# A change to a kernel

A Trainium2 kernel in raw Bass. Each change is traced through the code before it is run; then its result is given, and at the end why.

## The inputs

From the reference program:

~~~python
D_MODEL = 1024
BATCH = 1
SEQ = 512
DEPTH = 1
D_MIX = D_MODEL
D_A = D_MIX // 2
D_B = D_MIX - D_A
HEAD_DIM = 64
N_GROUPS_A = D_A // HEAD_DIM
N_GROUPS_B = D_B // HEAD_DIM
K_SHORT = 3
K_CONFORMER = 31
K_FFN = 3
D_FF = 2816
D_IN = 3 * D_A + 2 * D_B
RMS_EPS = 1e-6
LN_EPS = 1e-5
DEPTH_2 = 2
CHUNK = 64
N_MIXERS = 2
RET_HEADS = 4
RET_DK = D_MODEL // RET_HEADS
RET_DV = 2 * RET_DK
RET_QK = RET_HEADS * RET_DK
RET_VW = RET_HEADS * RET_DV
ROPE_BASE = 10000.0
ATT_HEADS = 16
ATT_DH = D_MODEL // ATT_HEADS
PAST_CHUNKS = 8
BAND_PAST = PAST_CHUNKS * CHUNK
BAND = (PAST_CHUNKS + 1) * CHUNK
MAX_REL = 256
REL_TABLE = MAX_REL + CHUNK
D_FF_2 = 4 * D_MODEL
EPS = 1e-6
_drawn_inputs = setup_inputs
def setup_inputs(seed=0):
    out = dict(first_inputs(seed))
    for name, value in second_inputs(seed + 1).items():
        if name != "x":
            out[name + "_2"] = value
    return out
def setup_inputs(seed=0):
    import zlib
    import numpy as np
    out = dict(_drawn_inputs(seed))
    spreads = {}
    factors = {'ln_b_b': 4.739,
     'ret_gn_g_2': 13.802,
     'att_rel_bias_2': 64.0,
     'mlp_norm_g_2': 4.615,
     'att_w_in_2': 3.485,
     'att_w_out_2': 3.43}
    for name, (base, spread) in spreads.items():
        noise = np.random.default_rng([zlib.crc32(name.encode()), seed]).standard_normal(out[name].shape)
        drawn = base * np.exp(spread * noise) if base else spread * noise
        out[name] = __import__('jax').numpy.asarray(drawn.astype(out[name].dtype))
    for name, factor in factors.items():
        out[name] = (out[name] * factor).astype(out[name].dtype)
    return out
~~~

## The kernel

This version passes the check below. Parts that the changes do not touch are left out, as marked.

~~~python
from contextlib import ExitStack
import concourse.bass as bass
from concourse import mybir
import numpy as np
F32 = mybir.dt.float32
F32R = mybir.dt.float32r
ALU = mybir.AluOpType
ACT = mybir.ActivationFunctionType
P = 128
SEQ = 512
D = 1024
KT = D // P
ST = SEQ // P
HALF = 128
FF = 2816
D_A = 512
TAPS = 31
PADC = TAPS // 2
UPW = SEQ + 2 * PADC
RET_HEADS = 4
ATT_HEADS = 16
MLP_CHUNKS = 4
# ... lines 23 to 28 stand in the diff
_at = 0
for _name, _n in (("norm_mix_g", 8), ("conv_a_w", 12), ("conv_b_b", 4), ("ln_b_g", 4), ("ln_b_b", 4),
                  ("norm_ffn_g", 8), ("norm_final_g", 8), ("mix_norm_g_2", 16), ("ret_gn_g_2", 16),
                  ("mlp_norm_g_2", 16), ("final_norm_g_2", 8), ("conv_b_w", 124), ("conv_ffn_w", 66)):
    ROWS[_name] = (_at, _n)
    _at += _n
N_ROWS = _at
TENSOR_TAPS = 11
FIRST_TAP_UNIT = MIX_UNITS - TENSOR_TAPS
FIRST_TAP = [0, 0, TENSOR_TAPS, TENSOR_TAPS]
POOL_SQUARES = (5, 6, 7)
X_LOADS = 4
BY_KEY = [0, 640, 1024, 512]
BY_QUERY = [0, 1024, 128, 512]
PACKED = 1280
TURNED = ((4, 0, 512), (5, 512, 512), (6, 1024, 256))
SCORES = {0: (2, 0), 2: (2, 128), 3: (3, 0), 1: (2, 0)}
K4_ORDER = [0, 2, 1, 3, 4, 6, 5, 7]
NATURAL = list(range(KT))
class Count:
    def __init__(self):
        self.n, self.turn, self.per = 0, None, 0
    def value(self, off=0):
        return self.n + off if self.turn is None else self.turn * self.per + (self.n + off)
    def beyond(self, k):
        return self.turn is not None or self.n > k
class Counts:
    def __init__(self, engine, sems):
        self.engine = engine
        self.of = {s: Count() for s in sems}
        self.block, self.unit = Count(), Count()
        self.latest = None
    def made(self, sem, k=1):
        self.of[sem].n += k
        self.latest = sem
        return k
    def next(self, sem, k=1):
        self.of[sem].n += k
        return self.of[sem].value()
    def now(self, sem):
        return self.of[sem].value()
    def own(self):
        return self.latest, self.of[self.latest].value()
    def repeat(self, turns, body):
        every = [*self.of.values(), self.block, self.unit]
        before = [x.n for x in every]
        body(0)
        per = [x.n - b for x, b in zip(every, before)]
        if turns == 1:
            return
        with self.engine.Fori(1, turns) as i:
            for x, b, p in zip(every, before, per):
                x.n, x.per, x.turn = b, p, i
            body(i)
        for x, b, p in zip(every, before, per):
            assert x.n - b == p
            x.n, x.turn = b + turns * p, None
def build(nc, phases, x_in, w_in, w_out, w_gate, w_up, w_down, ret_w_in, ret_w_out, att_w_in,
          att_w_out, w1, w2, rel_bias, params, consts, out):
    ident_c, cos_c, sin_c, decay_c = consts
    x_tiles = x_in.rearrange("(k p) s -> p k s", p=P)
    ctx = ExitStack()
    with ctx:
        def sb(name, shape, dt=F32):
            return ctx.enter_context(nc.sbuf_tensor(name, shape, dt))
        x = sb("x", [P, KT, SEQ])
        xh = sb("xh", [P, KT, SEQ], F32R)
        xl = sb("xl", [P, KT, SEQ], F32R)
        hh = sb("hid_hi", [P, KT, SEQ], F32R)
        hl = sb("hid_lo", [P, KT, SEQ], F32R)
        raw = sb("raw", [P, 2, 2048])
        wh = sb("w_hi", [P, 2, 2048], F32R)
        wl = sb("w_lo", [P, 2, 2048], F32R)
        qh = sb("q_hi", [P, 2, SEQ], F32R)
        ql = sb("q_lo", [P, 2, SEQ], F32R)
        kh = sb("k_hi", [P, 2, SEQ], F32R)
        kl = sb("k_lo", [P, 2, SEQ], F32R)
        avh = sb("att_v_hi", [P, ST, 256], F32R)
        avl = sb("att_v_lo", [P, ST, 256], F32R)
        pth = sb("probs_t_hi", [P, PACKED], F32R)
        ptl = sb("probs_t_lo", [P, PACKED], F32R)
        work = sb("work", [P, 8448])
        r_bc = sb("r_bc", [P, SEQ])
        ssq = sb("sum_of_squares", [P, SEQ])
        diag_rows = sb("diagonals", [P, SEQ])
        ident = sb("ident", [P, P])
        ones = sb("ones", [P, P])
        prm = sb("prm", [P, N_ROWS])
# ... lines 117 to 123 stand in the diff
        mv = cols[:, 24:32].rearrange("p (i c) -> p i c", c=2)
        mx, nmx, rs, rinv = (cols[:, 32 + 4 * k:36 + 4 * k] for k in range(4))
        bn = cols[:, 48:54]
        def part(at, *shape):
            n = int(np.prod(shape))
            v = work[:, at:at + n]
            return v if len(shape) == 1 else v.rearrange("p (a b) -> p a b", a=shape[0])
        upad, cacc, apad, gbuf, ybuf = (part(0, 4, UPW), part(2168, 4, SEQ), part(4216, 4, SEQ + 2),
                                        part(6272, 2, SEQ), part(7296, 2, SEQ))
        ln_squares = [apad[:, t, 0:SEQ] for t in range(4)]
        x_squares, ext = part(0, KT, SEQ), work[0:ATT_HEADS, 7296:7936]
        gpad, gconv, gact, hval = part(3072, 2, SEQ + 2), part(4100, 2, SEQ), part(5124, 2, SEQ), part(6148, 2, SEQ)
        cos, sin, decay = part(0, SEQ), part(512, SEQ), part(1024, RET_HEADS, SEQ)
        sg, o_sb, ptf = part(3072, 4, SEQ), part(5120, ST, SEQ), part(7168, PACKED)
        squares = part(5124, 4, SEQ)
        bias, probs = part(0, 4, SEQ), part(2048, 2, PACKED)
        def prow(name, r):
            at, n = ROWS[name]
            assert r < n if isinstance(r, int) else True
            if isinstance(r, int):
                return prm[:, at + r:at + r + 1]
            return prm[:, bass.ds(r + at, 1)]
        sems = []
        def sem(name):
            sems.append(ctx.enter_context(nc.semaphore(name)))
            return sems[-1]
        w_landed = [sem(f"w_landed{i}") for i in range(2)]
        bias_landed = [sem(f"bias_landed{i}") for i in range(4)]
        w_hi = sem("w_hi")
        w_lo = sem("w_lo")
        unit_done = sem("unit_done")
        unit_taken = sem("unit_taken")
        x_added = sem("x_added")
        x_ready = sem("x_ready")
        hid_ready = sem("hid_ready")
        hi_made = sem("hi_made")
        curve_made = sem("curve_made")
        to_hi = sem("to_hi")
        to_curve = sem("to_curve")
        stats_in = sem("stats_in")
        stats_done = sem("stats_done")
        turned = sem("turned")
        scores_done = sem("scores_done")
        mixed_done = sem("mixed_done")
        qk_ready = sem("qk_ready")
        pt_ready = sem("pt_ready")
        p_ready = sem("p_ready")
        s_taken = sem("s_taken")
        o_copied = sem("o_copied")
        dve_step = sem("dve_step")
        x_landed = [sem(f"x_landed{i}") for i in range(X_LOADS)]
        p_landed = sem("p_landed")
        c_landed = sem("c_landed")
        ext_landed = sem("ext_landed")
        ext_built = sem("ext_built")
        ext_stored = sem("ext_stored")
        tab_landed = sem("tab_landed")
        out_ready = sem("out_ready")
        out_stored = sem("out_stored")
        pool_squared = sem("pool_squared")
        ones_set = sem("ones_set")
        u_ready = sem("u_ready")
        taps_made = sem("taps_made")
        taps_done = sem("taps_done")
        conv_done = sem("conv_done")
        act_step = sem("act_step")
        turned_before_att = 4 * RET_HEADS if "ret" in phases else 0
        block = ctx.enter_context(nc.Block())
        n_blocks = sum({"mix": 14, "ffn": 34, "ret": 32, "mlp0": 32, "att": 16, "mlp1": 32}[f] for f in phases)
        def next_prep(f):
            k = phases.index(f) + 1
            if k == len(phases):
                return ("final", "final_norm_g_2", 0)
            return {"ffn": ("norm", "norm_ffn_g", 0), "ret": ("double", "mix_norm_g_2", 0),
                    "mlp0": ("norm", "mlp_norm_g_2", 0), "att": ("norm", "mix_norm_g_2", 8),
                    "mlp1": ("norm", "mlp_norm_g_2", 8)}[phases[k]]
        @block.sync
        def _(sp):
            c = Counts(sp, sems)
            def load(matrix, k0, nk, c0, width):
                slot = c.block.n % 2
                if c.block.beyond(1):
                    sp.wait_ge(w_lo, 2 * c.block.value(-1))
                dst = raw[:, slot, 0:nk * width].rearrange("p (k c) -> p k c", k=nk)
                rows = slice(k0, k0 + nk) if isinstance(k0, int) else bass.ds(k0, nk)
                wide = slice(c0, c0 + width) if isinstance(c0, int) else bass.ds(c0, width)
                src = matrix.rearrange("(k p) f -> p k f", p=P)[:, rows, wide]
                sp.dma_start(dst, src).then_inc(w_landed[slot], c.made(w_landed[slot], 16))
                c.block.n += 1
            def outs_k4(matrix, k0):
                for b in range(2):
                    load(matrix, k0, 4, 512 * b, 512)
            def outs_k8(matrix, k0, nk=KT):
                for b in range(4):
                    load(matrix, k0, nk, 256 * b, 256)
            for f in phases:
                if f == "mix":
                    for j in range(2):
                        load(w_in, 0, KT, 3 * D_A + 256 * j, 256)
                        if j == 0:
                            n = KT // X_LOADS
                            sp.dma_start(x[:, 0:n, :], x_tiles[:, 0:n, :]).then_inc(x_landed[0], 16)
                        load(w_in, 0, KT, 4 * D_A + 256 * j, 256)
                    for c0 in (0, 2 * D_A, D_A):
                        for j in range(2):
                            load(w_in, 0, KT, c0 + 256 * j, 256)
                    outs_k4(w_out, 0)
                    outs_k4(w_out, 4)
                if f == "ffn":
                    def chunk(i, tiles=8):
                        for b in range(tiles // 2):
                            load(w_gate, 0, KT, i * 1024 + 256 * b, 256)
                            load(w_up, 0, KT, i * 1024 + 256 * b, 256)
                        outs_k8(w_down, i * 8, tiles)
                    c.repeat(2, chunk)
                    chunk(2, 6)
                if f == "ret":
                    def head(h):
                        load(ret_w_in, 0, KT, h * 256, 256)
                        load(ret_w_in, 0, KT, h * 256 + 1024, 256)
                        for c0 in (2048, 2304, 4096, 4352):
                            load(ret_w_in, 0, KT, h * 512 + c0, 256)
                        outs_k4(ret_w_out, h * 4)
                    c.repeat(RET_HEADS, head)
                if f == "att":
                    def group(g):
                        for c0 in (0, 1024, 2048):
                            load(att_w_in, 0, KT, g * 256 + c0, 256)
# ... lines 252 to 257 left out
                if f in ("mlp0", "mlp1"):
                    m = int(f[-1])
                    def chunk(i, m=m):
                        for b in range(4):
                            load(w1[m], 0, KT, i * 1024 + 256 * b, 256)
                        outs_k8(w2[m], i * 8)
                    c.repeat(MLP_CHUNKS, chunk)
# ... lines 265 to 270 left out
        def _(pool):
            c = Counts(pool, sems)
            nc.gpsimd.memset(ones[:, :], 1.0).then_inc(ones_set, 1)
            def pair(i, first=False):
                for slot in range(2):
                    for half in range(2):
                        if first and (slot, half) == (1, 0):
# ... lines 278 to 286 left out
            pair(0, first=True)
            c.repeat(n_blocks // 2 - 1, pair)
        @block.tensor
        def _(pe):
            c = Counts(pe, sems)
            banks = [4]
            def product(o, a, b, first, last):
                nc.tensor.matmul(o, a[0], b[0], start=first, stop=False, skip_group_check=True)
# ... lines 295 to 313 left out
            def unit4(rhs, k0, ready=None, fresh=False, bank0=None):
# ... lines 315 to 318 left out
                for m, k in [(m, k) for tiles in ((0, 1, 2), (3,)) for m in range(2) for k in tiles]:
# ... lines 320 to 358 left out
            def unit_pair(rhs, nk=KT, order=None, ready=None, fresh=False, across=False, between=None):
                order = order or list(range(nk))
                late = nk // 2
                for part in (order[:-late], order[-late:]):
                    for n in range(2):
                        if between and n and part[0] != order[0]:
                            between()
                        first = part[0] == order[0]
                        if first:
# ... lines 368 to 379 left out
                        if not first:
# ... lines 381 to 387 left out
            for f in phases:
# ... lines 389 to 417 left out
                if f == "ffn":
                    def chunk(i, tiles=8, first=False):
                        if first:
                            first_units(order)
                        for _ in range(4 if first else 0, 2 * tiles):
                            unit8(X)
                        unit_pair(H, tiles, ready=hid_ready)
                        for _ in range(6):
                            unit8(H, tiles)
                    chunk(0, first=True)
                    chunk(1)
                    chunk(2, 6)
                    order = NATURAL
                if f == "ret":
                    def head(h, first=False):
                        if first:
# ... lines 434 to 437 left out
                        for n in range(3):
                            unit_v(X)
                            if first and n == 0:
# ... lines 441 to 476 left out
                if f in ("mlp0", "mlp1"):
                    def chunk(i, first=False):
                        if first:
                            first_units(order)
                        for _ in range(4 if first else 0, 8):
                            unit8(X)
                        unit_pair(H, ready=hid_ready)
                        for _ in range(6):
                            unit8(H)
                    chunk(0, True)
                    c.repeat(MLP_CHUNKS - 1, chunk)
                    order = NATURAL
                if f == "att":
# ... lines 490 to 495 left out
                    def scores(h, tiles):
                        if h % 2 == 0 and 0 in tiles:
                            pe.wait_ge(qk_ready, c.next(qk_ready, 2))
                        t, rows = h % 4 // 2, slice(64 * (h % 2), 64 * (h % 2) + 64)
                        for i in tiles:
# ... lines 501 to 506 left out
                            mm = product(ps[:, bank, at:at + n], [v[rows, t, P * i:P * (i + 1)] for v in (qh, ql)],
                                         [v[rows, t, 0:n] for v in (kh, kl)], True, True)
# ... lines 509 to 544 left out
                    for h in range(1, ATT_HEADS):
                        s, last_group = h % 4, h >= ATT_HEADS - 4
# ... lines 547 to 560 left out
                        if h + 1 < ATT_HEADS:
# ... lines 562 to 565 left out
                        if h + 1 < ATT_HEADS:
# ... lines 567 to 569 left out
                    mix(ATT_HEADS - 1)
                    banks[0] = 4
                    pe.wait_ge(hid_ready, c.next(hid_ready, 1))
                    unit4(H, 4, fresh=True)
                    for _ in range(3):
                        unit4(H, 4)
                    order = K4_ORDER
            stats()
            spread()
        @block.scalar
        def _(act):
            c = Counts(act, sems)
            act.dma_start(prm[:, :], params).then_inc(p_landed, 16)
            for i in range(X_LOADS):
                n = KT // X_LOADS
                if i:
                    act.dma_start(x[:, n * i:n * (i + 1), :], x_tiles[:, n * i:n * (i + 1), :]).then_inc(x_landed[i], 16)
            act.dma_start(ident[:, :], ident_c).then_inc(c_landed, 16)
            act.dma_start(ext[:, 255:575], rel_bias).then_inc(ext_landed, 16)
            def convert(n=1):
                for _ in range(n):
                    place = c.of[w_hi]
                    halves = place.n
                    if place.turn is None and halves >= 2 * n_blocks:
                        return
                    slot, half = halves // 2 % 2, halves % 2
                    act.wait_ge(w_landed[slot], place.value(-(halves % 4)) * 4 + 16)
                    cut = (slice(None), slot, slice(None), slice(HALF * half, HALF * (half + 1)))
                    view = [t[:, :, :].rearrange("p s (k c) -> p s k c", c=256)[cut] for t in (wh, raw)]
                    nc.scalar.activation(view[0], view[1], ACT.Copy).then_inc(w_hi, c.made(w_hi))
            def after_unit():
                act.wait_ge(unit_done, c.next(unit_done))
                c.unit.n += 1
                convert()
            def make_root():
                act.wait_ge(to_curve, c.next(to_curve))
                nc.scalar.activation(root, ms, ACT.Sqrt).then_inc(curve_made, c.made(curve_made))
            def hi_of(dst, src):
                act.wait_ge(to_hi, c.next(to_hi))
                nc.scalar.activation(dst, src, ACT.Copy).then_inc(hi_made, c.made(hi_made))
            def prep(d, place, kind, name, row):
                act.wait_ge(x_added, c.next(x_added))
                if kind == "norm":
                    nc.scalar.activation(xh[:, d, :], x[:, d, :], ACT.Copy, scale=prow(name, row + d)).then_inc(hi_made, c.made(hi_made))
                nc.scalar.activation(squares[:, 2 * (place % 2), :], x[:, d, :], ACT.Square).then_inc(curve_made, c.made(curve_made))
                if kind == "norm":
                    return
                act.wait_ge(curve_made, c.now(curve_made))
                if kind == "final":
                    nc.scalar.activation(x[:, d, :], x[:, d, :], ACT.Copy, scale=prow(name, row + d)).then_inc(hi_made, c.made(hi_made))
                    return
                nc.scalar.activation(x[:, d, :], x[:, d, :], ACT.Copy, scale=prow("norm_final_g", d)).then_inc(act_step, c.made(act_step))
                act.wait_ge(act_step, c.now(act_step))
                nc.scalar.activation(xh[:, d, :], x[:, d, :], ACT.Copy, scale=prow(name, row + d)).then_inc(hi_made, c.made(hi_made))
                nc.scalar.activation(squares[:, 2 * (place % 2) + 1, :], x[:, d, :], ACT.Square).then_inc(curve_made, c.made(curve_made))
            def out_units8(prepare=None):
                for d in range(KT):
                    if prepare:
                        prep(d, d, *prepare)
                    after_unit()
            def out_units4(prepare=None):
                for n, d in enumerate(K4_ORDER):
                    if prepare:
                        prep(d, n, *prepare)
                    if n % 2:
                        after_unit()
            def taken():
                act.wait_ge(unit_taken, c.unit.value(1))
            def value_hi(dst, c0):
                act.wait_ge(unit_done, c.unit.value(1))
                u, half = c.unit.n, c.unit.n % 2
                for m in range(2):
                    s = 2 * half + m
                    last = nc.scalar.activation(dst[:, s, c0:c0 + 256], ps[:, u % banks[0], 256 * m:256 * (m + 1)],
                                                ACT.Copy, scale=rc[:, s:s + 1])
# ... lines 645 to 651 stand in the diff
            convert(1)
            act.wait_ge(p_landed, 16)
            for d in range(KT):
                act.wait_ge(x_landed[d * X_LOADS // KT], 16)
                nc.scalar.activation(xh[:, d, :], x[:, d, :], ACT.Copy, scale=prow("norm_mix_g", d)).then_inc(
                    hi_made, c.made(hi_made))
                if d == 1:
                    convert(1)
                for k in range(4) if d == 3 else range(4, POOL_SQUARES[0]) if d == KT - 1 else ():
# ... lines 661 to 669 stand in the diff
                    make_root()
                    for u in range(MIX_UNITS):
                        g = u - FIRST_TAP_UNIT + 2
                        if 0 <= g < TENSOR_TAPS:
                            for m in range(2):
                                last = nc.scalar.activation(tap_w[:, g % 4, m, :], ident[:, :], ACT.Copy,
                                                            scale=prow("conv_b_w", 4 * g + 2 + m))
                            last.then_inc(taps_made, c.made(taps_made))
                        after_unit()
                        if u in (3, 7):
                            for t in range(2):
                                act.wait_ge(unit_taken, c.unit.value(t - 1))
                                nc.scalar.activation(gbuf[:, t, :], gbuf[:, t, :], ACT.Sigmoid).then_inc(curve_made, c.made(curve_made))
                        if u >= 16:
                            hi_of(hh[:, u - 16, :], ybuf[:, u % 2, :])
                    after_unit()
                    for t in range(4):
                        act.wait_ge(to_curve, c.next(to_curve))
                        nc.scalar.activation(ln_squares[t], cacc[:, t, :], ACT.Square).then_inc(curve_made, c.made(curve_made))
                    after_unit()
                    make_root()
                    after_unit()
                    for t in range(4):
                        act.wait_ge(to_curve, c.next(to_curve))
                        nc.scalar.activation(cacc[:, t, :], cacc[:, t, :], ACT.Silu, scale=prow("ln_b_g", t),
                                                   bias=prow("ln_b_b", t)).then_inc(act_step, c.made(act_step))
                        act.wait_ge(*c.own())
                        nc.scalar.activation(hh[:, 4 + t, :], cacc[:, t, :], ACT.Copy).then_inc(hi_made, c.made(hi_made))
                    after_unit()
                    out_units4(nxt)
                if f == "ffn":
                    for dst, src in ((cos, cos_c), (sin, sin_c), (decay, decay_c)) if "ret" in phases else ():
                        act.dma_start(dst, src).then_inc(tab_landed, 16)
                    def chunk(i, tiles=8, prepare=None, first=False):
                        for b in range(tiles // 2):
                            ahead = first and b == 0
                            if ahead:
                                after_unit()
                                after_unit()
                            for t in range(2):
                                if not ahead:
                                    after_unit()
                                act.wait_ge(to_curve, c.next(to_curve))
                                nc.scalar.activation(gact[:, t, :], gconv[:, t, :], ACT.Silu).then_inc(curve_made, c.made(curve_made))
                            for t in range(2):
                                after_unit()
                                hi_of(hh[:, 2 * b + t, :], hval[:, t, :])
                        out_units8(prepare)
                    make_root()
                    chunk(0, first=True)
                    chunk(1)
                    chunk(2, 6, nxt)
                if f == "ret":
                    def head(h, prepare=None):
                        for dst in (qh, kh):
                            after_unit()
                            after_unit()
                            hi_of(dst[:, :, :], sg[:, 0:2, :])
                            if h == 0 and dst is qh:
                                make_root()
                        def v_unit(n):
                            value_hi(hh[:, 4:8, :], 256 * (n // 2))
                            act.wait_ge(unit_done, c.next(unit_done))
                            c.unit.n += 1
                            if n % 2:
                                convert(2)
                        for n in range(3):
                            v_unit(n)
                        for j in range(ST):
                            act.wait_ge(to_hi, c.next(to_hi))
                            cut = slice(BY_KEY[j], BY_KEY[j] + SEQ - P * j)
                            nc.scalar.activation(pth[:, cut], ptf[:, cut], ACT.Copy).then_inc(hi_made, c.made(hi_made))
                        v_unit(3)
                        def gate(j):
                            taken()
                            nc.scalar.activation(sg[:, j, :], sg[:, j, :], ACT.Silu).then_inc(curve_made, c.made(curve_made))
                            after_unit()
                        after_unit()
                        for i in range(ST):
                            act.wait_ge(mixed_done, c.next(mixed_done))
                            nc.scalar.activation(o_sb[:, i, :], ps[:, 6 + i % 2, :], ACT.Copy).then_inc(o_copied, c.made(o_copied))
                        act.wait_ge(unit_taken, c.unit.value(0))
                        nc.scalar.activation(sg[:, 0, :], sg[:, 0, :], ACT.Silu).then_inc(curve_made, c.made(curve_made))
                        make_root()
                        gate(1)
                        gate(2)
                        for j in range(3):
                            hi_of(hh[:, j, :], sg[:, j, :])
                        gate(3)
                        hi_of(hh[:, 3, :], sg[:, 3, :])
                        out_units4(prepare)
                    make_root()
                    head(0)
                    head(1)
                    head(2)
                    head(3, nxt)
                if f in ("mlp0", "mlp1"):
                    if f == "mlp0" and "att" in phases:
                        act.wait_ge(ext_stored, 16)
                        for h in range(4):
                            load_bias(h)
                    def chunk(i, prepare=None, first=False):
                        for u in range(8):
                            for _ in range((2, 0, 1, 1, 1, 1, 1, 1)[u] if first else 1):
                                after_unit()
                            hi_of(hh[:, u, :], hval[:, u % 2, :])
                        out_units8(prepare)
                    make_root()
                    chunk(0, first=True)
                    chunk(1)
                    chunk(2)
                    chunk(MLP_CHUNKS - 1, nxt)
                if f == "att":
                    banks[0] = 2
                    make_root()
                    def qk_done(n):
                        act.wait_ge(unit_done, c.next(unit_done))
                        c.unit.n += 1
                        convert((1, 0, 2, 1)[n])
                    def qk_hi(n, later=0):
                        act.wait_ge(unit_taken, c.unit.value(-later))
                        dst = (qh, kh)[n % 2]
                        nc.scalar.activation(dst[:, n // 2, :], hval[:, n % 2, :], ACT.Copy).then_inc(hi_made, c.made(hi_made))
                    def qk_unit(n):
                        qk_hi(n, -1)
                        qk_done(n)
                    def v_unit(n):
                        value_hi(avh, 0)
                        act.wait_ge(unit_done, c.next(unit_done))
                        c.unit.n += 1
                        if n:
                            convert(2)
                    def exps(h):
                        act.wait_ge(to_curve, c.next(to_curve))
                        for i in range(ST):
                            cut = slice(BY_QUERY[i], BY_QUERY[i] + P * (i + 1))
                            last = nc.scalar.activation(probs[:, h % 2, cut], probs[:, h % 2, cut], ACT.Exp,
                                                        bias=nmx[:, i:i + 1], accum_out=rs[:, i:i + 1])
                        last.then_inc(curve_made, c.made(curve_made))
                        if h + 4 < ATT_HEADS:
                            load_bias(h + 4)
                    def probs_hi():
                        for bank, at, n in TURNED:
                            act.wait_ge(turned, c.next(turned))
                            nc.scalar.activation(pth[:, at:at + n], ps[:, bank, 0:n], ACT.Copy).then_inc(hi_made, c.made(hi_made))
                    def mixed_hi(h):
                        rows = slice(64 * (h % 2), 64 * (h % 2) + 64)
                        act.wait_ge(mixed_done, c.next(mixed_done))
                        nc.scalar.activation(hh[rows, h // 2, :], ps[rows, 7, :], ACT.Copy).then_inc(hi_made, c.made(hi_made))
                    qk_done(0)
                    qk_done(1)
                    qk_hi(0, 1)
                    qk_hi(1)
                    for n in (2, 3):
                        qk_done(n)
                        qk_hi(n)
                    c.of[turned].n = turned_before_att
                    v_unit(0)
                    exps(0)
                    v_unit(1)
                    probs_hi()
                    exps(1)
                    for h in range(1, ATT_HEADS):
                        s, last_group = h % 4, h >= ATT_HEADS - 4
                        if s == 0:
                            qk_unit(3)
                            mixed_hi(h - 1)
                            v_unit(0)
                            probs_hi()
                            exps(h + 1)
                            v_unit(1)
# ... lines 841 to 846 left out
                        if h + 1 < ATT_HEADS:
# ... lines 848 to 850 left out
                    mixed_hi(ATT_HEADS - 1)
# ... lines 852 to 855 left out
        def _(dve):
# ... lines 857 to 894 left out
            def start_sums(prepare, signal):
                if prepare[0] == "double":
                    V.memset(r_bc[:, :], 0.0).then_inc(dve_step, c.made(dve_step))
                V.memset(ssq[:, :], 0.0).then_inc(signal, c.made(signal))
            def next_input(d, place, prepare, signal, last):
                kind, name, row = prepare
# ... lines 901 to 913 left out
            def finish_tile(order, n, prepare, signal):
                if n == 0:
                    start_sums(prepare, signal)
                else:
                    next_input(order[n - 1], n - 1, prepare, signal, False)
                if n == KT - 1:
                    next_input(order[n], n, prepare, dve_step, True)
            def out_units8(prepare=None):
                for d in range(KT):
                    dve.wait_ge(unit_done, c.next(unit_done))
                    signal = x_added if prepare else unit_taken
                    V.tensor_tensor(x[:, d, :], x[:, d, :], bank(), ALU.add).then_inc(signal, c.made(signal))
                    if prepare:
                        finish_tile(NATURAL, d, prepare, unit_taken)
                    c.unit.n += 1
            def out_units4(prepare=None, between=None):
                for n, d in enumerate(K4_ORDER):
# ... lines 931 to 934 left out
                    signal = x_added if prepare else ends
                    V.tensor_tensor(x[:, d, :], x[:, d, :], ps[:, 2 * half + m, :], ALU.add).then_inc(signal, c.made(signal))
                    if prepare:
                        finish_tile(K4_ORDER, n, prepare, ends)
# ... lines 939 to 954 left out
            for first in (0, 4):
                for d in range(first, first + 4):
                    dve.wait_ge(x_landed[d * X_LOADS // KT], 16)
                    input_lo(d, "norm_mix_g", 0)
                for d in range(first, first + 4):
# ... lines 960 to 969 left out
            V.tensor_copy(ext[:, 0:255], ext[:, 255:256].to_broadcast([ATT_HEADS, 255])).then_inc(dve_step, c.made(dve_step))
            V.memset(ext[:, 575:640], 0.0).then_inc(ext_built, c.made(ext_built))
# ... lines 972 to 976 left out
            for f in phases:
                nxt = next_prep(f)
                if f == "mix":
                    factor()
                    conv_at = list(FIRST_TAP)
                    def conv(pair, taps):
                        for _ in range(taps):
                            for t in (2 * pair, 2 * pair + 1):
# ... lines 985 to 988 left out
                                first, last = k == FIRST_TAP[t], k == TAPS - 1
                                dve.wait_ge(dve_step, c.of[dve_step].n - (0 if first or last else 1))
                                src, w = upad[:, t, k:k + SEQ], prow("conv_b_w", 4 * k + t)
                                signal = conv_done if last and t < 2 else dve_step
                                if first:
# ... lines 994 to 1027 left out
                    dve.wait_ge(ext_stored, 16)
# ... lines 1029 to 1049 left out
                    tiles = [cacc[:, t, :] for t in range(4)]
                    def layer_norm(n):
                        if n == 0:
                            dve.wait_ge(stats_done, c.next(stats_done))
                            dve.wait_ge(*c.own())
                            for t in tiles:
# ... lines 1056 to 1069 left out
                        if n == 2:
                            for t in tiles:
                                V.tensor_tensor(t, t, ps[:, 5, :], ALU.mult).then_inc(to_curve, c.made(to_curve))
                            for t in range(4):
                                hid_lo(4 + t, tiles[t])
                    out_units4(between=layer_norm)
                    out_units4(nxt)
                if f == "ffn":
                    V.memset(gpad[:, :, 0:1], 0.0).then_inc(dve_step, c.made(dve_step))
                    V.memset(gpad[:, :, SEQ + 1:SEQ + 2], 0.0).then_inc(dve_step, c.made(dve_step))
                    def chunk(i, tiles=8, prepare=None):
                        for b in range(tiles // 2):
                            for t in range(2):
                                w = [prow("conv_ffn_w", (FF // P) * k + 8 * i + 2 * b + t) for k in range(3)]
                                scaled(gpad[:, t, 1:1 + SEQ])
                                dve.wait_ge(*c.own())
                                g = gconv[:, t, :]
                                V.tensor_scalar(g, gpad[:, t, 0:SEQ], w[0], None, ALU.mult).then_inc(dve_step, c.made(dve_step))
                                dve.wait_ge(dve_step, c.now(dve_step))
                                V.scalar_tensor_tensor(g, gpad[:, t, 1:1 + SEQ], w[1], g, ALU.mult, ALU.add).then_inc(dve_step, c.made(dve_step))
                                dve.wait_ge(dve_step, c.now(dve_step))
                                V.scalar_tensor_tensor(g, gpad[:, t, 2:2 + SEQ], w[2], g, ALU.mult, ALU.add).then_inc(to_curve, c.made(to_curve))
                                if b and not t:
                                    hid_lo(2 * b - 1, hval[:, 1, :])
                            for t in range(2):
                                scaled(hval[:, t, :])
                                dve.wait_ge(*c.own())
                                dve.wait_ge(curve_made, c.next(curve_made))
                                V.tensor_tensor(hval[:, t, :], hval[:, t, :], gact[:, t, :], ALU.mult).then_inc(to_hi, c.made(to_hi))
                                if t:
                                    hid_lo(2 * b, hval[:, 0, :])
                        hid_lo(tiles - 1, hval[:, 1, :])
                        out_units8(prepare)
                    factor()
                    chunk(0)
                    chunk(1)
                    chunk(2, 6, nxt)
                if f == "ret":
# ... lines 1108 to 1145 left out
                    def head(h, prepare=None, first=False):
                        rope(qh, ql)
                        if first:
# ... lines 1149 to 1151 left out
                        rope(kh, kl, take_r1=first)
# ... lines 1153 to 1156 left out
                        for j in range(ST):
# ... lines 1158 to 1160 left out
                            dec = decay[:, h, 0:n] if isinstance(h, int) else \
                                decay[:, bass.ds(h, 1), 0:n].rearrange("p a b -> p (a b)")
# ... lines 1163 to 1196 left out
                        if first:
# ... lines 1198 to 1200 left out
                        out_units4(prepare)
# ... lines 1202 to 1224 left out
                    head(0, first=True)
# ... lines 1226 to 1228 left out
                if f in ("mlp0", "mlp1"):
                    if f == "mlp0" and "att" in phases:
                        V.memset(bias[0:64, :, 448:512], MASKED).then_inc(dve_step, c.made(dve_step))
                    def chunk(i, prepare=None):
                        for u in range(8):
                            dve.wait_ge(unit_done, c.next(unit_done))
                            h = hval[:, u % 2, :]
                            dve.wait_ge(*c.own())
                            V.scalar_tensor_tensor(h, bank(), 0.0, r_bc[:, :], ALU.max, ALU.mult).then_inc(unit_taken, c.made(unit_taken))
                            dve.wait_ge(unit_taken, c.now(unit_taken))
                            c.unit.n += 1
                            V.tensor_tensor(h, h, h, ALU.mult).then_inc(to_hi, c.made(to_hi))
                            if u:
                                hid_lo(u - 1, hval[:, (u - 1) % 2, :])
                        hid_lo(KT - 1, hval[:, 1, :])
                        out_units8(prepare)
                    factor()
                    c.repeat(MLP_CHUNKS - 1, chunk)
                    chunk(MLP_CHUNKS - 1, nxt)
                if f == "att":
# ... lines 1249 to 1266 left out
                    def maxima(h, tiles=SCORES):
                        dve.wait_ge(bias_landed[h % 4], 32 * (h // 4 + 1))
                        for i in tiles:
# ... lines 1270 to 1273 left out
                            V.tensor_tensor_reduce(probs[:, h % 2, BY_QUERY[i]:BY_QUERY[i] + n], ps[:, bk, at:at + n],
                                                        bias[:, h % 4, SEQ - n:SEQ], 1.0, MASKED, ALU.add, ALU.max,
                                                        mx[:, i:i + 1]).then_inc(s_taken, c.made(s_taken))
                        if 1 not in tiles:
# ... lines 1278 to 1293 left out
                    def mixed_lo(h):
                        rows = slice(64 * (h % 2), 64 * (h % 2) + 64)
                        dve.wait_ge(hi_made, c.next(hi_made))
                        V.tensor_tensor(hl[rows, h // 2, :], ps[rows, 7, :], hh[rows, h // 2, :].bitcast(F32),
# ... lines 1298 to 1316 left out
                    for h in range(1, ATT_HEADS):
                        s, last_group = h % 4, h >= ATT_HEADS - 4
# ... lines 1319 to 1331 left out
                        if h + 1 < ATT_HEADS:
                            maxima(h + 1, (0, 2, 3))
                        mixed_lo(h - 1)
                        if h + 1 < ATT_HEADS:
                            maxima(h + 1, (1,))
                        probs_lo()
                        if h + 1 < ATT_HEADS:
                            normalise(h + 1)
                    out_narrow(3)
                    mixed_lo(ATT_HEADS - 1)
# ... lines 1342 to 1347 left out
PHASES = ["mix", "ffn", "ret", "mlp0", "att", "mlp1"]
# ... lines 1349 to 1361 left out
def program(nc, a, phases=PHASES):
    consts = [a["const_ident"], a["const_cos"], a["const_sin"], a["const_decay"]]
    build(nc, phases, a["x"], a["w_in"][0], a["w_out"][0], a["w_gate"][0], a["w_up"][0], a["w_down"][0],
# ... lines 1365 to 1374 left out
def kernel(**inputs):
# ... lines 1376 to 1379 left out
    for name, v in laid_out(inputs).items():
        arrays[f"in_{name}_dram"] = v
        tensors[name] = nc.dram_tensor(f"in_{name}_dram", v.shape, mybir.dt.from_np(v.dtype), kind="ExternalInput").ap()
    tensors["out"] = nc.dram_tensor("out_0_dram", (D, SEQ), F32, kind="ExternalOutput").ap()
# ... lines 1384 to 1386 left out
~~~

## The check

Each version is built for the chip and then run in the instruction-level simulator with its race detector on. The run must end, and the outputs must be finite and agree with the reference within bounds. A version can fail by a data race, a semaphore race, a deadlock, NaN or inf, wrong values, a read of memory that it has not written, or a refusal by the build. The simulator fills memory that was never written with NaN and refuses most reads of bytes that still belong to an earlier tile.

## Change 1, to the kernel above

~~~diff
--- before.py
+++ after.py
@@ -23,6 +23,7 @@
 EPS = 1e-6
 LN_EPS = 1e-5
 REL = 320
+EXT = 640
 MASKED = -3.0e38
 MIX_UNITS = 20
 ROWS = {}
@@ -117,7 +118,7 @@
         cols = sb("cols", [P, 64])
         tap_w = sb("tap_w", [P, 4, 2, P])
         ps = ctx.enter_context(nc.psum_tensor("ps", [P, 8, SEQ], F32))
-        bias_dram = nc.dram_tensor("bias_by_query", (ATT_HEADS, P, SEQ), F32).ap()
+        bias_rows = nc.dram_tensor("bias_rows", (ATT_HEADS, EXT), F32).ap()
         diag = diag_rows[:, :].rearrange("p (i c) -> p i c", i=ST)
         ms, root, rc, t4 = (cols[:, 4 * k:4 * k + 4] for k in range(4))
         ms2, r1c = cols[:, 16:20], cols[:, 20:24]
@@ -645,7 +646,8 @@
                 last.then_inc(hi_made, c.made(hi_made))
             def load_bias(h):
                 for p0, n in ((0, 448), (64, SEQ)):
-                    act.dma_start(bias[p0:p0 + 64, h % 4, 0:n], bias_dram[h, p0:p0 + 64, 0:n]).then_inc(bias_landed[h % 4], 16)
+                    skewed = bass.AP(bias_rows.tensor, h * EXT + P - 1 - p0, [[-1, 64], [1, n]])
+                    act.dma_start(bias[p0:p0 + 64, h % 4, 0:n], skewed).then_inc(bias_landed[h % 4], 16)
             act.wait_ge(ones_set, 1)
             nc.scalar.activation(cols[:, 0:1], ones[:, 0:1], ACT.Copy).then_inc(act_step, c.made(act_step))
             banks = [4]
@@ -661,9 +663,7 @@
                     nc.scalar.activation(x_squares[:, k, :], x[:, k, :], ACT.Square).then_inc(curve_made, c.made(curve_made))
             convert(2)
             act.wait_ge(ext_built, 1)
-            rows = ext[:, 0:SEQ]
-            skewed = bass.AP(rows.tensor, rows.offset + P - 1, [rows.ap[0], [-1, P], [1, SEQ]])
-            act.dma_start(bias_dram, skewed).then_inc(ext_stored, 16)
+            act.dma_start(bias_rows, ext[:, :]).then_inc(ext_stored, 16)
             for f in phases:
                 nxt = next_prep(f)
                 if f == "mix":
~~~

### Trace

1. The diff, hunk by hunk.
   - Hunk 1 adds the constant `EXT = 640`.
   - Hunk 2 replaces DRAM `bias_dram` (16, 128, 512) with `bias_rows` (16, 640), fp32.
   - Hunk 3 changes the source in `load_bias`: a hand-built pattern over `bias_rows`, offset `h * EXT + P - 1 - p0`, dims `[[-1, 64], [1, n]]`. The destination `bias[p0:p0 + 64, h % 4, 0:n]` and `bias_landed[h % 4]` stay.
   - Hunk 4 replaces the skewed SBUF read feeding `bias_dram` with `act.dma_start(bias_rows, ext[:, :])`. It still raises `ext_stored` by 16.

2. Shapes of the store. `ext` is `work[0:ATT_HEADS, 7296:7936]`, so 16 partitions by 640 columns. `bias_rows` is (16, 640). Shapes and dtype agree, so no cast is needed on the ACT queue. Dim 0 carries the partitions and dim 1 stays inside the row, as the Trainium skill's DMA page requires of an SBUF side. Both dim sizes are 16 and rows are 2560 bytes, far below the 65,535-descriptor limit.

3. Does the store read an unwritten column? The old pattern read 127 - p + c: lowest 127 - 127 + 0 = 0, highest 127 - 0 + 511 = 638. The new one reads 0 to 639, so column 639 is newly read. The writers are `ext[:, 0:255]` by `tensor_copy`, `ext[:, 255:575]` by the `rel_bias` DMA, and `ext[:, 575:640]` by `V.memset(ext[:, 575:640], 0.0)`. These cover 255 + 320 + 65 = 640 columns. Column 639 belongs to the memset that itself raises `ext_built`, and ACT waits `act.wait_ge(ext_built, 1)`. The added column closes there.

4. Are the other two writers ordered before the store? `tensor_copy` precedes the memset on VectorE, whose queue is strict FIFO, and `ext_built` comes from the later one. The wait on `ext_landed` is not among the printed lines. The bytes 0 to 638 were already read under the same `ext_built` wait, and the diff neither removes a wait nor moves this store. No new dependence arises from the changed access beyond column 639, which step 3 closes.

5. Can `ext` be overwritten while the store reads it? `ybuf` occupies work 7296 to 8319 and overlaps `ext`. Inside mix, VectorE has `dve.wait_ge(ext_stored, 16)`. The single store still brings exactly 16. `gbuf` ends at 7295, and `x_squares` ends at 4095, so neither touches it. The exact `ybuf` writers lie in left-out lines, but the wait's threshold and its producer's place are unchanged.

6. DRAM read after write. Before the first loads, at mlp0, ACT has `act.wait_ge(ext_stored, 16)`, then `load_bias(h)` for 0 to 3. A full DMA count means all data landed. Later calls, `load_bias(h + 4)` in `exps`, follow on the same issuing engine after that wait. Nothing rewrites `bias_rows` in the printed code. Issue order alone is not relied upon.

7. Values. The old value was bias_dram[h, p, c] = ext[h, 127 - p + c]. The new one, with p = p0 + q, reads flat h·640 + 127 - p0 - q + c, which is ext[h, 127 - p + c].
   - First load, h = 0, p0 = 0, n = 448: q = 0 gives 127 to 574; q = 63 gives 64 to 511.
   - p0 = 64, n = 512: q = 0 gives 63 to 574; q = 63 gives 0 to 511.
   - Middle, h = 8, p0 = 64, q = 63: starts at 5120, the start of row 8.
   - Last, h = 15: highest is 9600 + 574 = 10174, below 10240.

   No access leaves its head's row, in either direction.

8. Is the reversed pattern legal? The source is DRAM, where dim 0 is not a partition; its step of -1 is a plain address step and the last dim is contiguous. Source elements repeat among rows, which the Trainium skill's DMA rules permit for a source. Destination elements are named once. Shapes are (64, n) on both sides. The `bass.AP(tensor, offset, list)` form matches the removed call, which also had a -1 step. `h` comes from Python ranges, so the offset is an integer.

9. Semaphores. Each `load_bias` still issues two DMAs of 16, total 32, matching `32 * (h // 4 + 1)`: heads 0, 4, 12 need 32, 64, 128. Columns 448 to 511 of partitions 0 to 63 still come from the `MASKED` memset. The destination region and its reuse timing are unchanged.

10. Names. `bias_rows` is bound in `build` before the scalar block; `EXT` is global. No printed line still names `bias_dram`. SBUF space does not grow.

11. Weighing. No fault was found. The riskiest new access is the reversed DRAM read crossing a row at q = 63 or h = 15; the arithmetic on `h * EXT + P - 1 - p0` closes it, and `act.wait_ge(ext_stored, 16)` orders it. The forecast is a pass, with residual doubt about the builder's handling of a leading negative DRAM step.

Verdict before the run: it passes the check (chance of passing: 93 in 100).

### Result

The version was refused by the build.

~~~text
ValueError: I-10409: neuron-cc cannot compile the DMA traced at kernel.py:650. Its source access pattern on bias_rows is [[-1, 64], [1, 448]] ([step, count] in elements, after Bass reshaped it to match the other side), starting at element 127. Dim 0 has a step of -1, and only a later dim may step backwards through DRAM. Issue one DMA for each step of dim 0, or copy in forward order and reorder afterwards (a matmul with a flipped identity reverses the partitions of finite values).
  line 1385, in kernel: r = _run(nc, [arrays], core_ids=[0])
~~~

## Why change 1 failed

Another version passed the same check. Against the failing version (the hunks that bear on the fault; 5 others are left out):

~~~diff
--- before.py
+++ after.py
@@ -118,6 +119,7 @@
         cols = sb("cols", [P, 64])
         tap_w = sb("tap_w", [P, 4, 2, P])
         ps = ctx.enter_context(nc.psum_tensor("ps", [P, 8, SEQ], F32))
+        bias_dram = nc.dram_tensor("bias_by_query", (ATT_HEADS, P, SEQ), F32).ap()
         bias_rows = nc.dram_tensor("bias_rows", (ATT_HEADS, EXT), F32).ap()
         diag = diag_rows[:, :].rearrange("p (i c) -> p i c", i=ST)
         ms, root, rc, t4 = (cols[:, 4 * k:4 * k + 4] for k in range(4))
@@ -644,10 +647,13 @@
                     last = nc.scalar.activation(dst[:, s, c0:c0 + 256], ps[:, u % banks[0], 256 * m:256 * (m + 1)],
                                                 ACT.Copy, scale=rc[:, s:s + 1])
                 last.then_inc(hi_made, c.made(hi_made))
+            def spread_bias(n):
+                q = P // BIAS_PIECES
+                skewed = bass.AP(bias_rows.tensor, P - 1 - q * n, [[EXT, ATT_HEADS], [-1, q], [1, SEQ]])
+                act.dma_start(bias_dram[:, q * n:q * (n + 1), :], skewed).then_inc(bias_spread, 16)
             def load_bias(h):
                 for p0, n in ((0, 448), (64, SEQ)):
-                    skewed = bass.AP(bias_rows.tensor, h * EXT + P - 1 - p0, [[-1, 64], [1, n]])
-                    act.dma_start(bias[p0:p0 + 64, h % 4, 0:n], skewed).then_inc(bias_landed[h % 4], 16)
+                    act.dma_start(bias[p0:p0 + 64, h % 4, 0:n], bias_dram[h, p0:p0 + 64, 0:n]).then_inc(bias_landed[h % 4], 16)
             act.wait_ge(ones_set, 1)
             nc.scalar.activation(cols[:, 0:1], ones[:, 0:1], ACT.Copy).then_inc(act_step, c.made(act_step))
             banks = [4]
~~~

The deciding rule comes from the message: on a DRAM source, "Dim 0 has a step of -1, and only a later dim may step backwards through DRAM".

In `load_bias`, `skewed` is built over `bias_rows` with dims `[[-1, 64], [1, n]]`. For h = 0, p0 = 0, n = 448 the start is 0·640 + 128 - 1 - 0 = 127. That is exactly the reported `[[-1, 64], [1, 448]]` from element 127, so the build refuses the DMA.

The kernel before the change also used a -1 step, but in `[rows.ap[0], [-1, P], [1, SEQ]]`. There dim 0 was the SBUF row dim and -1 stood in dim 1. Its `load_bias` read `bias_dram` forwards.

The repair's `spread_bias` reads `bias_rows` as `[[EXT, ATT_HEADS], [-1, q], [1, SEQ]]`. Dim 0 now steps +640 and the -1 moves to dim 1. Pieces of `q = P // BIAS_PIECES` rows fill the restored `bias_dram`, and `load_bias` reads that forwards again. Each piece raises `bias_spread` by 16; the calls of `spread_bias` and the waits around them are in hunks not printed here. This removes the refused pattern itself rather than silencing the check.

On a chip. The build refuses this version, so no program exists and nothing reaches a chip.

The trace in hindsight. Step 8 went wrong. It called dim 0's -1 "a plain address step" because the source is DRAM, and supported that with "matches the removed call, which also had a -1 step". The first part assumed that DRAM takes a backward step in any dim. The second compared only the presence of the -1, not its place or its memory. The removed line reads `[rows.ap[0], [-1, P], [1, SEQ]]`: an SBUF source with -1 in dim 1. The new line reads `[[-1, 64], [1, n]]`: a DRAM source with -1 leading. Setting the two lists side by side would have shown that the passing code gave no precedent, although the refusal rule itself had to be known.

Step 11 did name "a leading negative DRAM step" as residual doubt, yet still forecast a pass. The arithmetic of steps 3, 7 and 9 recounts correctly: 640 columns written, highest element 10174, and 32, 64 and 128 awaited. Correct addresses do not make the pattern compilable.

To carry over. When a change moves a reversed DMA read to a DRAM source, check which dim carries the negative step: dim 0 may not step backwards through DRAM, while dim 1 does in the repair, with the last dim contiguous. A reversed pattern in the older code is a precedent only if its step has the same dim position and memory space.
